# A change to a kernel

A Trainium2 kernel in raw Bass. Each change is traced through the code before it is run; then its result is given, and at the end why.

## The inputs

From the reference program:

~~~python
D_MODEL = 2048
BATCH = 1
SEQ = 256
DEPTH = 1
HEAD_DIM = 128
MIX_WIDTH = D_MODEL
N_HEADS_DIFF = MIX_WIDTH // (2 * HEAD_DIM)
N_HEADS_DIL = MIX_WIDTH // (2 * HEAD_DIM)
DIFF_QK_DIM = HEAD_DIM // 2
DIFF_WIDTH = N_HEADS_DIFF * HEAD_DIM
DIL_WIDTH = N_HEADS_DIL * HEAD_DIM
IN_COLS = 3 * DIFF_WIDTH + 3 * DIL_WIDTH
D_FF = 4 * D_MODEL
DILATION_CONFIGS = ((128, 1), (512, 4), (2048, 16))
BLOCK = 128
ROPE_THETA = 10000.0
LN_EPS = 1e-5
SUBLN_EPS = 1e-5
NEG = -1e30
DEEPNORM_ALPHA = (2.0 * DEPTH) ** 0.25
DEEPNORM_BETA = (8.0 * DEPTH) ** -0.25
kernel_name = "hymba_diffattn_dilated_sqrelu_deepnorm"
_drawn_inputs = setup_inputs
def setup_inputs(seed: int = 0) -> dict:
    key = jax.random.key(seed)
    ks = jax.random.split(key, 16)
    f32 = jnp.float32
    x = jax.random.normal(ks[0], (BATCH, SEQ, D_MODEL), f32)
    w_in = jax.random.normal(ks[1], (DEPTH, D_MODEL, IN_COLS), f32) * D_MODEL ** -0.5
    col_scale = jnp.concatenate([
        jnp.ones((2 * DIFF_WIDTH,), f32), jnp.full((DIFF_WIDTH,), DEEPNORM_BETA, f32),
        jnp.ones((2 * DIL_WIDTH,), f32), jnp.full((DIL_WIDTH,), DEEPNORM_BETA, f32)])
    w_in = w_in * col_scale
    lambda_q1 = 0.1 * jax.random.normal(ks[2], (DEPTH, DIFF_QK_DIM), f32)
    lambda_k1 = 0.1 * jax.random.normal(ks[3], (DEPTH, DIFF_QK_DIM), f32)
    lambda_q2 = 0.1 * jax.random.normal(ks[4], (DEPTH, DIFF_QK_DIM), f32)
    lambda_k2 = 0.1 * jax.random.normal(ks[5], (DEPTH, DIFF_QK_DIM), f32)
    subln_g = 1.0 + 0.02 * jax.random.normal(ks[6], (DEPTH, HEAD_DIM), f32)
    w_out = jax.random.normal(ks[7], (DEPTH, MIX_WIDTH, D_MODEL), f32) * (MIX_WIDTH ** -0.5 * DEEPNORM_BETA)
    ln1_g = 1.0 + 0.02 * jax.random.normal(ks[8], (DEPTH, D_MODEL), f32)
    ln1_b = 0.02 * jax.random.normal(ks[9], (DEPTH, D_MODEL), f32)
    w_ff1 = jax.random.normal(ks[10], (DEPTH, D_MODEL, D_FF), f32) * (D_MODEL ** -0.5 * DEEPNORM_BETA)
    w_ff2 = jax.random.normal(ks[11], (DEPTH, D_FF, D_MODEL), f32) * (D_FF ** -0.5 * DEEPNORM_BETA)
    ln2_g = 1.0 + 0.02 * jax.random.normal(ks[12], (DEPTH, D_MODEL), f32)
    ln2_b = 0.02 * jax.random.normal(ks[13], (DEPTH, D_MODEL), f32)
    return {"x": x, "w_in": w_in, "lambda_q1": lambda_q1, "lambda_k1": lambda_k1,
            "lambda_q2": lambda_q2, "lambda_k2": lambda_k2, "subln_g": subln_g,
            "w_out": w_out, "ln1_g": ln1_g, "ln1_b": ln1_b, "w_ff1": w_ff1,
            "w_ff2": w_ff2, "ln2_g": ln2_g, "ln2_b": ln2_b}
def setup_inputs(seed=0):
    import zlib
    import numpy as np
    out = dict(_drawn_inputs(seed))
    spreads = {}
    factors = {'lambda_k2': 6.302,
     'subln_g': 22.287,
     'ln1_g': 7.801,
     'ln1_b': 7.542,
     'ln2_g': 8.483,
     'ln2_b': 8.076}
    for name, (base, spread) in spreads.items():
        noise = np.random.default_rng([zlib.crc32(name.encode()), seed]).standard_normal(out[name].shape)
        drawn = base * np.exp(spread * noise) if base else spread * noise
        out[name] = __import__('jax').numpy.asarray(drawn.astype(out[name].dtype))
    for name, factor in factors.items():
        out[name] = (out[name] * factor).astype(out[name].dtype)
    return out
~~~

## The kernel

This version passes the check below. Parts that the changes do not touch are left out, as marked.

~~~python
import concourse.bass as bass
import numpy as np
from concourse import mybir
P = 128
F32 = mybir.dt.float32
F32R = mybir.dt.float32r
ALU = mybir.AluOpType
ACT = mybir.ActivationFunctionType
AX = mybir.AxisListType
SEQ, D_MODEL, D_FF, HEAD_DIM = 256, 2048, 8192, 128
TT = SEQ // P
HEADS = D_MODEL // HEAD_DIM
# ... lines 13 to 16 left out
NC = 512
CHUNKS = D_MODEL // NC
CHUNKS_FF = D_FF // NC
KU = 2
SLOTS = 4
UPH = KT // KU
GROUPS = 4
PER_GROUP = HEADS // GROUPS
IN_CHUNKS = 3 * GROUPS
U_OUT = UPH * IN_CHUNKS
U_FF1 = U_OUT + UPH * CHUNKS
TPC = NC // P
# ... lines 29 to 43 left out
IN_PLAN = []
# ... lines 45 to 47 left out
IN_UNITS = [(c, k) for c, (which, group, half) in enumerate(IN_PLAN)
            for k in range(UPH if which == 2 else KT // KQ)]
CHUNK_END = [max(u for u, (c, k) in enumerate(IN_UNITS) if c == i) for i in range(len(IN_PLAN))]
ROPE_CHUNK = [i for i, (which, group, half) in enumerate(IN_PLAN) if which < 2]
VALUE_CHUNK = [i for i, (which, group, half) in enumerate(IN_PLAN) if which == 2]
# ... lines 53 to 79 stand in the diff
TAIL = 3
LAST_PIECES = [(0, slice(0, 1024)), (0, slice(1024, 2048)), (1, slice(0, 512)),
               (1, slice(512, 1024)), (1, slice(1024, 1536)), (1, slice(1536, 1792)),
               (1, slice(1792, 2048))]
LAMBDA_INIT = 0.8 - 0.6
EPS = 1e-5
ALPHA = 2.0 ** 0.25
# ... lines 87 to 96 left out
def constant_table():
    table = np.zeros((P, T_COLS), np.float32)
    table[:, T_ID:T_ID + P] = np.eye(P, dtype=np.float32)
    for at, dim in ((T_ROPE_A, HALF_DIM), (T_ROPE_B, HEAD_DIM)):
# ... lines 101 to 104 left out
        for n, whole in enumerate((np.concatenate([cos, cos], 1), np.concatenate([-sin, sin], 1))):
# ... lines 106 to 108 left out
    count = np.zeros((SEQ, SEQ))
    for window, dilation in DILATION_CONFIGS:
        count += causal & ((t - u) % dilation == 0) & (t - u <= window)
    for at, added in ((T_MASK_A, np.where(causal, 0.0, NEG)),
                      (T_MASK_B, np.where(count > 0, np.log(np.maximum(count, 1)), NEG))):
# ... lines 114 to 118 left out
def hybrid_layer(nc, x, x_turned, w_in, lq1, lk1, lq2, lk2, subln_g, w_out, ln1_g, ln1_b, w_ff1, w_ff2,
                 ln2_g, ln2_b, table, out):
    base = -(-nc.sbuf_base // 64) * 64
    KB = 1024
    def at(name, shape, dtype, offset):
        return nc.alloc_sbuf_tensor_at(name, shape, dtype, offset=base + offset)
    w_raw = at("w_raw", [P, SLOTS, KU * NC], F32, 0)
# ... lines 126 to 132 stand in the diff
    x1T = at("x1T", [P, KT, 2, SEQ], F32R, X0)
    x1T_hi, x1T_lo = x1T[:, :, 0, :], x1T[:, :, 1, :]
    H0 = X0 + 32 * KB
    hid = at("hid", [P, 96 * KB // 4], F32R, H0)
    zeros = at("zeros", [P, P], F32, H0)
# ... lines 138 to 152 left out
    qT = at("qT", [P, 2, PER_GROUP, SEQ], F32, X0)
    kT = at("kT", [P, 2, PER_GROUP, SEQ], F32, X0 + 8 * KB)
    v_sb = at("v_sb", [P, TT, NC], F32, X0 + 16 * KB)
# ... lines 156 to 171 stand in the diff
    squares = at("squares", [P, TT, P], F32, A0 + 22 * KB)
    def part(first, n):
        return small[:, first:first + n]
    neg_max, row_sum = part(0, 4), part(4, 4)
    inv_sums = [part(8, 4), part(100, 4)]
# ... lines 177 to 182 left out
    stats = part(48, TT * CHUNKS * 6)
# ... lines 184 to 189 left out
    low_ps, high_ps = bank("low_ps", 0, 2 * TT), bank("high_ps", 4, 2 * TT)
# ... lines 191 to 196 left out
    def sem(name):
        sems[name] = nc.alloc_semaphore(name)
        return sems[name]
# ... lines 200 to 204 left out
    w_rounded, w_split, w_used = sem("w_rounded"), sem("w_split"), sem("w_used")
# ... lines 206 to 210 left out
    powers_ready, zeroed = sem("powers_ready"), sem("zeroed")
    y1_loaded, x_rounded, x_split = sem("y1_loaded"), sem("x_rounded"), sem("x_split")
    turned, turn_rounded, turn_split = sem("turned"), sem("turn_rounded"), sem("turn_split")
    proj_done, v_copied = sem("proj_done"), sem("v_copied")
    rope_terms, roped = sem("rope_terms"), sem("roped")
    low_copied, qk_summed, rotated = sem("low_copied"), sem("qk_summed"), sem("rotated")
    scores_done, masked, max_found = sem("scores_done"), sem("masked"), sem("max_found")
    exp_done, sum_inverted = sem("exp_done"), sem("sum_inverted")
    diff_scaled, combined = sem("diff_scaled"), sem("combined")
    probs_turned, probsT_copied = sem("probs_turned"), sem("probsT_copied")
    pv_done, squared = sem("pv_done"), sem("squared")
    mean_ready, root_ready, scale_ready = sem("mean_ready"), sem("root_ready"), sem("scale_ready")
    o_ready, o_turned = sem("o_ready"), sem("o_turned")
    mix_rounded, mix_split = sem("mix_rounded"), sem("mix_split")
    out_done, y1_summed, y1_stats = sem("out_done"), sem("y1_summed"), sem("y1_stats")
    moments, var_ready, std_ready = sem("moments"), sem("var_ready"), sem("std_ready")
    centred, x1_ready = sem("centred"), sem("x1_ready")
# ... lines 228 to 239 stand in the diff
    out_d = out.rearrange("b (t p) d -> p (b t) d", p=P)
    def by_unit(w):
        return w.rearrange("l (u k p) (c n) -> p (l u) k c n", k=KU, p=P, n=NC)
    w_qk_d = w_in.rearrange("l (u k p) (c n) -> p (l u) k c n", k=KQ, p=P, n=2 * P)
    w_in_d, w_out_d, w_ff1_d = by_unit(w_in), by_unit(w_out), by_unit(w_ff1)
    w_ff2_d = w_ff2.rearrange("l (t p) (h n) -> p (l t) h n", p=P, n=HALF)
    def ff1_raw(n):
        u = U_FF1 + n
        return (n % SLOTS, u // SLOTS) if n < FF1_PART else ((n + 2) % SLOTS, u // SLOTS)
# ... lines 249 to 270 stand in the diff
        g, part = i // 3, i % 3
        return 6 * (g // 2) + 2 * part + g % 2
    def load_chunk_unit(sp, w, u, row, chunk, slot, back=SLOTS):
        if u >= SLOTS:
            sp.wait_ge(w_split, u - (back - 1))
        dst = w_raw[:, slot, :].rearrange("p (k n) -> p k n", k=KU)
        sp.dma_start(dst, w[:, row, :, chunk, :]).then_inc(w_loaded[slot], 16)
    def load_in_unit(sp, u):
        c, k = IN_UNITS[u]
        which, group, half = IN_PLAN[c]
# ... lines 281 to 285 left out
        sp.dma_start(w_raw[:, u % SLOTS, :].rearrange("p (k n) -> p k n", k=KQ),
                     w_qk_d[:, k, :, 2 * chunk + half, :]).then_inc(w_loaded[u % SLOTS], 16)
    def sync_program(sp):
# ... lines 289 to 305 left out
        sp.wait_ge(w_used, U_OUT + OUT_END[1])
# ... lines 307 to 316 left out
        for q in range(PART_END):
            load_pair(sp, q)
        for i in range(*FF_PARTS[1]):
            for k in range(UPH):
                load_late_unit(sp, i, k)
# ... lines 322 to 329 stand in the diff
        for i, (tt, cols) in enumerate(LAST_PIECES):
            sp.wait_ge(y2_ready, i + 1)
            sp.dma_start(out_d[:, tt, cols], y1[:, tt, cols]).then_inc(stored, 16)
        sp.wait_ge(stored, 16 * len(LAST_PIECES))
# ... lines 334 to 340 stand in the diff
        sp.dma_start(w_raw[:, slot, :].rearrange("p (k n) -> p k n", k=KU),
                     w_ff1_d[:, k, :, i, :]).then_inc(w_loaded[slot], 16)
    def load_pair(sp, q):
        p, t = PAIRS[q]
        part, half = PASSES[p]
        first = q - (PART_END if part else 0)
        if first < 2:
# ... lines 348 to 357 stand in the diff
    def tensor_program(pe):
        def warm_up(count):
            for _ in range(count):
                pe.matmul(proj_ps[1][:, 0, 0:P], zeros[:, :], zeros[:, :], start=True, stop=True)
        def transpose_piece(i):
# ... lines 363 to 366 left out
            for t in range(TPC):
                k = c * TPC + t
                ins = pe.transpose(piece_ps[i % 4][:, t * P:(t + 1) * P],
                                   y1[:, tt, k * P:(k + 1) * P], ident_t[:, :])
            ins.then_inc(turned, 1)
        def half_products(k, home, left_hi, left_lo, acc, cols, kts, tt):
            right_hi, right_lo, slot = home
            toks = slice(tt * P, (tt + 1) * P)
            for kk in range(KU):
                t = KU * k + kk
                hi, lo = left_hi(t), left_lo(t)
# ... lines 378 to 382 left out
                ins = pe.matmul(acc[:, tt, 0:cols], lo[:, toks], right_hi[:, slot, w],
                                start=False, stop=(t == kts - 1))
            return ins
        def products(u, k, left_hi, left_lo, acc, cols, kts, free=None, tok_done=None, tts=(0, 1),
# ... lines 387 to 391 left out
            for tt in tts:
# ... lines 393 to 395 left out
                ins = half_products(k, home or (w_hi, w_lo, slot), left_hi, left_lo, acc, cols,
# ... lines 397 to 401 left out
        def tok_by_tok(unit, first, count, inside=None):
# ... lines 403 to 407 left out
        def score(h):
# ... lines 409 to 413 left out
            for m in range(maps_of(h)):
                rows = slice(m * width, (m + 1) * width)
                for tt in range(TT):
                    ins = pe.matmul(scores_ps[:, m, keys_of(tt)],
# ... lines 418 to 478 left out
        def first_unit(k):
            for kk in range(KU):
# ... lines 481 to 491 left out
                for tt in range(TT):
                    ins = pe.matmul(proj_ps[0][:, tt, :], xT_hi[:, t, tt * P:(tt + 1) * P],
# ... lines 494 to 535 left out
        after = {(1, UPH - 4): 0, (1, UPH - 2): 1}
        tok_by_tok(lambda k, tts: out_unit(UPH * (CHUNKS - 1) + k, tts), UPH - BY_TOK, BY_TOK,
                   {when: lambda i=i: transpose_piece(i) for when, i in after.items()})
        def first_ff1_unit(k, tts=(0, 1)):
            def free(tt):
                pe.wait_ge(y1_summed, TT * (CHUNKS - 2) + tt + 1)
            for tt in tts:
                pe.wait_ge(turn_split, PIECES.index((tt, KU * k // TPC)) + 1)
            products(U_FF1 + k, k, lambda t: x1T_hi[:, t, :], lambda t: x1T_lo[:, t, :], acc_ps, NC,
                     KT, free, ff1_done, tts, home=(side_hi, side_lo, k) if k < SLOTS else None)
        def turn_hidden():
            pe.wait_ge(hid_squared, 1)
            dst = scores_ps.rearrange("p b n -> p (b n)")
            for t in range(TPC):
                for tt in range(TT):
                    ins = pe.transpose(dst[:, t * SEQ + tt * P:t * SEQ + (tt + 1) * P],
                                       relu[:, tt, t * P:(t + 1) * P], ident_t[:, :])
            ins.then_inc(hid_turned, 1)
        def hidden_unit(i, k, banks):
# ... lines 555 to 564 stand in the diff
            slot = k % SLOTS
            for b in (2, 3, 0, 1) if i == 1 else range(TPC):
                if k == 0 and i == 1 and b == 0:
                    pe.wait_ge(relu_done, TT)
                for kk in range(KU):
# ... lines 570 to 581 left out
                    else:
                        of_lo()
                        ins = of_hi()
            ins.then_inc(w_used, 1)
        def three(acc, c, block, right_hi, right_lo, start, stop):
            hi, lo = hid_block(c, block, False), hid_block(c, block, True)
# ... lines 588 to 659 stand in the diff
        for i in range(1, FF_PARTS[0][1]):
            for k in range(UPH):
                hidden_unit(i, k, banks_of(i))
# ... lines 663 to 666 left out
        for i in range(*FF_PARTS[1]):
            for k in range(UPH):
                hidden_unit(i, k, banks_of(i))
        for q in range(PART_END, len(PAIRS) - TAIL):
            pair_group(q)
# ... lines 672 to 678 stand in the diff
    def scalar_program(act):
        def round_unit(u, slot, lap, back=SLOTS, units=1):
            act.wait_ge(w_loaded[slot], 16 * lap)
            if u >= SLOTS:
                act.wait_ge(w_used, u - (back - 1))
            act.activation(w_hi[:, slot, :], w_raw[:, slot, :], ACT.Copy).then_inc(w_rounded, units)
        def round_spare(n, slot, lap, hi):
            act.wait_ge(w_loaded[slot], 16 * lap)
            act.activation(hi[:, n, :], w_raw[:, slot, :], ACT.Copy).then_inc(w_rounded, 1)
        def step(n):
            round_unit(n + SLOTS, n % SLOTS, n // SLOTS + 2)
        def ahead_mlp(first, k, back=SLOTS, units=1):
            round_unit(first + (k + SLOTS), k % SLOTS, first // SLOTS + (k // SLOTS + 1),
                       back=back, units=units)
# ... lines 693 to 707 left out
        def rotate(r):
            act.wait_ge(qk_summed, r + 1)
            half = P // maps_of(PER_GROUP * (r // 4)) // 2
            for first in range(0, P, 2 * half):
                for a, b in ((first, first + half), (first + half, first)):
                    ins = act.activation(qk_rot[a:a + half, :, :], qk_sum[b:b + half, :, :], ACT.Copy)
            ins.then_inc(rotated, 1)
        def exponentials(h):
            act.wait_ge(max_found, 2 * h + 2)
            for tt in range(TT):
                for m in range(maps_of(h)):
                    i = 2 * tt + m
                    ins = act.activation(probs[:, m, keys_of(tt)], scores[:, m, keys_of(tt)], ACT.Exp,
# ... lines 721 to 725 left out
        def square_sums(h):
            act.wait_ge(pv_done, h + 1)
            act.wait_ge(sum_inverted, h + 1)
            for tt in range(TT):
                ins = act.activation(squares[:, tt, :], out_ps[:, 0, tt * P:(tt + 1) * P], ACT.Square,
# ... lines 731 to 733 left out
        def scale_output(h):
            act.wait_ge(scale_ready, h + 1)
            for tt in range(TT):
                ins = act.activation(o_sb[:, tt, :], out_ps[:, 0, tt * P:(tt + 1) * P], ACT.Copy,
# ... lines 738 to 810 left out
        def relu_first(tt):
            if tt == 0:
                act.wait_ge(ff1_done, 1)
            else:
                act.wait_ge(w_used, U_FF1 + UPH)
            act.activation(relu[:, tt, :], acc_ps[:, tt, :], ACT.Relu).then_inc(relu_done, 1)
        def round_first_hidden():
            act.wait_ge(hid_turned, 1)
            act.activation(hid_part(0, False), scores_ps.rearrange("p b n -> p (b n)"),
                           ACT.Copy).then_inc(hid_rounded, 1)
# ... lines 821 to 879 stand in the diff
        relu_first(1)
        ahead_mlp(U_FF1, UPH - 1)
        for i in range(1, FF_PARTS[0][1]):
            for k in range(UPH if i < FF_PARTS[0][1] - 1 else UPH - SLOTS):
# ... lines 884 to 888 left out
            if i < FF_PARTS[0][1] - 1:
                copy_low_part(i)
        round_pair(0)
        round_pair(1)
# ... lines 893 to 900 stand in the diff
        for i in range(*FF_PARTS[1]):
            for k in range(UPH if i < FF_PARTS[1][1] - 1 else UPH - SLOTS):
                if i > FF_PARTS[1][0] and k == 1:
                    round_hidden(i - 1)
                round_late(UPH * i + k + SLOTS)
# ... lines 906 to 920 stand in the diff
            dve.tensor_tensor(w_lo[:, slot, :], w_raw[:, slot, :], w_hi[:, slot, :].bitcast(F32),
                              ALU.subtract).then_inc(w_split, units)
        def split_spare(n, u, slot, hi):
            dve.wait_ge(w_rounded, u + 1)
            dve.tensor_tensor(spare_lo[:, n, :], w_raw[:, slot, :], hi[:, n, :].bitcast(F32),
                              ALU.subtract).then_inc(w_split, 1)
        def ahead(first, k, units=1):
            split_unit(first + (k + SLOTS), k % SLOTS, units)
        def split_x(i):
            dve.wait_ge(x_rounded, i + 1)
            hi, lo = (t[:, i * KU:(i + 1) * KU, :] for t in (xT_hi, xT_lo))
            dve.tensor_tensor(lo, x_raw[:, i * KU:(i + 1) * KU, :], hi.bitcast(F32),
                              ALU.subtract).then_inc(x_split, 1)
# ... lines 934 to 943 left out
        def rope(r):
# ... lines 945 to 948 left out
            group, half = r // 4, r // 2 % 2
# ... lines 950 to 973 left out
        def combine(h):
            inv_sum = inv_sums[h % 2]
            dve.wait_ge(sum_inverted, h + 1)
            if maps_of(h) == 1:
                for tt in range(TT):
                    ins = dve.tensor_scalar(final_probs[:, keys_of(tt)], probs[:, 0, keys_of(tt)],
# ... lines 980 to 986 left out
            for tt in range(TT):
                ins = dve.scalar_tensor_tensor(
# ... lines 989 to 992 left out
        def split_mix(h):
            dve.wait_ge(mix_rounded, h + 1)
            src, hi, lo = out_ps[:, 0, SEQ:2 * SEQ], mixT_hi[:, h, :].bitcast(F32), mixT_lo[:, h, :]
# ... lines 996 to 1055 left out
        def add_residual(n, y, acc, tok_done, end, summed, tts=(0, 1)):
            if y is y1:
                dve.wait_ge(y1_loaded, 16 * UPH)
            for tt in tts:
                if tt == 0:
# ... lines 1061 to 1076 stand in the diff
                        stats[:, tt * CHUNKS * 6:(tt + 1) * CHUNKS * 6]).then_inc(moments, 1)
        def centre(norm, tt, cols, y, gb):
            dve.wait_ge(moments, TT * norm + tt + 1)
            dve.scalar_tensor_tensor(out=y[:, tt, cols], in0=y[:, tt, cols],
                                     scalar=mean_var[:, 2 * tt:2 * tt + 1], in1=gb[:, 0, cols],
                                     op0=ALU.subtract, op1=ALU.mult).then_inc(centred, 1)
        def finish_norm(norm, count, tt, cols, y, gb, ready):
            dve.wait_ge(centred, count)
            dve.wait_ge(std_ready, TT * norm + tt + 1)
            dve.scalar_tensor_tensor(out=y[:, tt, cols], in0=y[:, tt, cols],
                                     scalar=inv_std[:, tt:tt + 1], in1=gb[:, 1, cols],
                                     op0=ALU.mult, op1=ALU.add).then_inc(ready, 1)
# ... lines 1089 to 1105 left out
        def split_piece(i):
            tt, c = PIECES[i]
            dve.wait_ge(turn_rounded, i + 1)
            where = (slice(None), slice(c * TPC, (c + 1) * TPC), slice(tt * P, (tt + 1) * P))
# ... lines 1110 to 1130 left out
        ahead(U_FF1, 0, units=SLOTS + 1)
# ... lines 1132 to 1146 left out
        def square_first():
            dve.wait_ge(relu_done, TT)
            dve.tensor_tensor(relu[:, :, :], relu[:, :, :], relu[:, :, :], ALU.mult).then_inc(
                hid_squared, 1)
        def split_first_hidden():
            dve.wait_ge(hid_rounded, 1)
# ... lines 1153 to 1264 stand in the diff
            first = tt * CHUNKS * 6 + n * 6
            dve.bn_stats(stats[:, first:first + 6], y1[:, tt, n * NC:(n + 1) * NC]).then_inc(y2_stats, 1)
        def final_moments(tt, counted):
            dve.wait_ge(y2_stats, counted)
            dve.bn_aggr(mean_var[:, 2 * tt:2 * tt + 2],
                        stats[:, tt * CHUNKS * 6:(tt + 1) * CHUNKS * 6]).then_inc(moments, 1)
# ... lines 1271 to 1282 left out
        split_pair(0)
        split_pair(1)
        square_hidden(FF_PARTS[0][1] - 1)
# ... lines 1286 to 1299 stand in the diff
            for k in range(UPH if i < FF_PARTS[1][1] - 1 else UPH - SLOTS):
                if i > FF_PARTS[1][0] and k == 1:
                    split_hidden(i - 1)
                split_late(UPH * i + k + SLOTS)
# ... lines 1304 to 1329 stand in the diff
            pieces = [cols for t, cols in LAST_PIECES if t == tt]
            if tt == 0:
                add_tail(0, 0, 2, 2, 1)
# ... lines 1333 to 1414 left out
~~~

## The check

Each version is built for the chip and then run in the instruction-level simulator with its race detector on. The run must end, and the outputs must be finite and agree with the reference within bounds. A version can fail by a data race, a semaphore race, a deadlock, NaN or inf, wrong values, a read of memory that it has not written, or a refusal by the build. The simulator fills memory that was never written with NaN and refuses most reads of bytes that still belong to an earlier tile. The race detector takes semaphore waits and drains, with what follows from them, as order. Queue order serves between TensorE's matmuls and transposes, except in the row-tile case below; on another engine it does not order a compute instruction's write after an earlier compute instruction's read, whatever the distance. It also counts as data races, when nothing orders them, two engines on one PSUM bank and 32-partition quadrant, reads included; two matmuls from different row tiles of one tiling mode into one bank and quadrant; and two Pool instructions in which different Q7 cores both read or both write the same 16 partitions, the cores being counted from each operand's start partition. A wait on an engine's compute instruction covers its earlier compute instructions. Most reads of SBUF or PSUM bytes last written under another tensor's name are refused, padding included.

## Change 1, to the kernel above

~~~diff
--- before.py
+++ after.py
@@ -53,27 +53,14 @@
 ROPE_AFTER = [CHUNK_END[i] for i in ROPE_CHUNK]
 VALUES_AFTER = [CHUNK_END[i] for i in VALUE_CHUNK]
 FF_PARTS = ((0, 7), (7, 16))
-FAST_CHUNKS = range(1, CHUNKS_FF - 1)
-BLOCKS = [11 if c in FAST_CHUNKS else 8 for c in range(CHUNKS_FF)]
-HID_AT = [2 * sum(BLOCKS[FF_PARTS[c >= FF_PARTS[0][1]][0]:c]) for c in range(CHUNKS_FF)]
+HID_AT = [2 * 2 * TPC * (c - (0 if c < FF_PARTS[0][1] else FF_PARTS[0][1])) for c in range(CHUNKS_FF)]
 HALF = D_MODEL // 2
 FF1_PART = UPH * FF_PARTS[0][1]
-def is_fast(t):
-    return t % TPC == 2 and t // TPC in FAST_CHUNKS
-def pass_order(part, half):
-    tiles = [t for c in range(*FF_PARTS[part]) for t in (TPC * c, TPC * c + 2)]
-    fast, plain = [t for t in tiles if is_fast(t)], [t for t in tiles if not is_fast(t)]
-    order = []
-    for i, t in enumerate(fast):
-        order += [plain[i], t] if (part, half) == (1, 0) else [t, plain[i]]
-    return order + plain[len(fast):]
 PASSES = [(part, half) for part in range(2) for half in range(2)]
-PAIRS = [(p, t) for p, (part, half) in enumerate(PASSES) for t in pass_order(part, half)]
+PAIRS = [(p, t) for p, (part, half) in enumerate(PASSES)
+         for t in range(TPC * FF_PARTS[part][0], TPC * FF_PARTS[part][1], 2)]
 PASS_START = [min(q for q, (of, t) in enumerate(PAIRS) if of == p) for p in range(len(PASSES))]
 PASS_END = [max(q for q, (of, t) in enumerate(PAIRS) if of == p) + 1 for p in range(len(PASSES))]
-NTH = [sum(is_fast(t) == is_fast(PAIRS[q][1]) for p, t in PAIRS[:q]) for q in range(len(PAIRS))]
-FAST_END = [sum(is_fast(t) for p, t in PAIRS[:end]) for end in PASS_END]
-PLAIN_END = [end - fast for end, fast in zip(PASS_END, FAST_END)]
 PART_END = PASS_END[1]
 PAIR_SLOT = [q % 3 if q < PART_END else (1, 0, 2)[(q - PART_END) % 3] for q in range(len(PAIRS))]
 PAIR_LAP = [PAIR_SLOT[:q].count(PAIR_SLOT[q]) + 1 for q in range(len(PAIRS))]
@@ -126,7 +113,7 @@
     w_hi = at("w_hi", [P, SLOTS, KU * NC], F32R, 16 * KB)
     w_lo = at("w_lo", [P, SLOTS, KU * NC], F32R, 32 * KB)
     relu = at("relu", [P, TT, NC], F32, 48 * KB)
-    hidden = at("hidden", [P, 11, P], F32, 48 * KB)
+    hidden = at("hidden", [P, 2 * TPC, P], F32, 48 * KB)
     small = at("small", [P, 256], F32, 53 * KB + 512)
     ident_t = at("ident_t", [P, P], F32, 54 * KB + 512)
     X0 = 55 * KB
@@ -156,16 +143,8 @@
     probs = at("probs", [P, 2, KEYS], F32, X0 + 20 * KB)
     x_raw = at("x_raw", [P, KT, SEQ], F32, A0 + 24 * KB)
     y1 = at("y1", [P, TT, D_MODEL], F32, A0 + 24 * KB)
-    E0 = H0 + 120 * KB
-    sum_raw = at("sum_raw", [P, 4 * NC], F32, E0)
-    sum_lo = at("sum_lo", [P, 4 * NC], F32R, E0)
-    sum_hi = at("sum_hi", [P, 4 * NC], F32R, H0 + 96 * KB)
-    own_hi = [at("own_hi0", [P, 3 * NC], F32R, H0 + 74 * KB), at("own_hi1", [P, 3 * NC], F32R, X0)]
-    own_lo = [at("own_lo0", [P, 3 * NC], F32R, H0 + 80 * KB),
-              at("own_lo1", [P, 3 * NC], F32R, X0 + 6 * KB)]
     more_raw = [at("more_raw0", [P, 4 * NC], F32, H0 + 86 * KB),
                 at("more_raw1", [P, 4 * NC], F32, X0 + 12 * KB)]
-    mid = at("mid", [P, 2, NC], F32, E0 + 8 * KB)
     final_probs = at("final_probs", [P, KEYS], F32, 48 * KB)
     probsT = at("probsT", [P, KEYS], F32, 48 * KB + 1536)
     o_sb = at("o_sb", [P, TT, P], F32, 48 * KB + 3072)
@@ -228,12 +207,8 @@
     ff1_done, relu_done, hid_squared = sem("ff1_done"), sem("relu_done"), sem("hid_squared")
     hid_copied, hid_summed = sem("hid_copied"), sem("hid_summed")
     hid_turned, hid_rounded, hid_split = sem("hid_turned"), sem("hid_rounded"), sem("hid_split")
-    hid_powered, hid_formed = sem("hid_powered"), sem("hid_formed")
     pair_loaded = [sem(f"pair_loaded{s}") for s in range(3)]
     plain_rounded, plain_split, plain_used = sem("plain_rounded"), sem("plain_split"), sem("plain_used")
-    fast_summed, fast_rounded = sem("fast_summed"), sem("fast_rounded")
-    fast_split, fast_used = sem("fast_split"), sem("fast_used")
-    first_copied, mid_made, low_drained = sem("first_copied"), sem("mid_made"), sem("low_drained")
     y2_summed, tail_done, tail_summed = sem("y2_summed"), sem("tail_done"), sem("tail_summed")
     y2_stats, y2_ready, stored = sem("y2_stats"), sem("y2_ready"), sem("stored")
     x_d = x.rearrange("b (t p) d -> p (b t) d", p=P)
@@ -249,22 +224,22 @@
     def banks_of(i):
         return low_ps if i % 2 else high_ps
     def hid_block(c, b, low):
-        first = (HID_AT[c] + (BLOCKS[c] if low else 0) + b) * P
+        first = (HID_AT[c] + (2 * TPC if low else 0) + b) * P
         return hid[:, first:first + P]
     def hid_part(c, low):
-        first = (HID_AT[c] + (BLOCKS[c] if low else 0)) * P
-        return hid[:, first:first + BLOCKS[c] * P]
+        first = (HID_AT[c] + (2 * TPC if low else 0)) * P
+        return hid[:, first:first + 2 * TPC * P]
     def pair_raw(q):
         s = PAIR_SLOT[q]
         if s == 2:
             return more_raw[PASSES[PAIRS[q][0]][0]][:, :]
         return w_raw[:, 2 * s:2 * s + 2, :].rearrange("p s n -> p (s n)")
-    def plain_home(n):
-        if n == PLAIN_END[-1] - 1:
-            return sum_hi[:, :], sum_lo[:, :]
-        where = slice(2 * (n % 2), 2 * (n % 2) + 2)
+    def plain_home(q):
+        where = slice(2 * (q % 2), 2 * (q % 2) + 2)
         return (w_hi[:, where, :].rearrange("p s n -> p (s n)"),
                 w_lo[:, where, :].rearrange("p s n -> p (s n)"))
+    def sums_of(p):
+        return high_ps if p % 2 else low_ps
     def maps_of(h):
         return 2 if h < N_DIFF else 1
     def in_chunk(i):
@@ -322,8 +297,7 @@
         for q in range(PART_END, len(PAIRS)):
             load_pair(sp, q)
             if q == PASS_START[3] + 12:
-                sp.wait_ge(fast_used, 3 * (FAST_END[2] + 2))
-                sp.wait_ge(plain_used, PLAIN_END[2] + 2)
+                sp.wait_ge(plain_used, PASS_END[2] + 2)
                 for n, v in enumerate((ln2_g, ln2_b)):
                     sp.dma_start(ln2_gb[:, n, :], v.partition_broadcast(P).rearrange(
                         "p l d -> p (l d)")).then_inc(gb2_loaded, 16)
@@ -334,7 +308,7 @@
     def load_late_unit(sp, i, k):
         n = UPH * i + k
         if n < FF1_PART + SLOTS:
-            sp.wait_ge(plain_split, PLAIN_END[1] - (2 if n < FF1_PART + 2 else 0))
+            sp.wait_ge(plain_split, PART_END - (1 if n < FF1_PART + 2 else 0))
         else:
             sp.wait_ge(w_split, U_FF1 + n - (SLOTS - 1))
         slot = ff1_raw(n)[0]
@@ -348,10 +322,8 @@
             sp.wait_ge(w_split, U_FF1 + UPH * FF_PARTS[part][1] - 2 + 2 * first)
         elif first == 2:
             sp.wait_ge(w_used, U_FF1 + (UPH * CHUNKS_FF if part else UPH))
-        elif is_fast(PAIRS[q - 3][1]):
-            sp.wait_ge(fast_split, 3 * (NTH[q - 3] + 1))
         else:
-            sp.wait_ge(plain_split, NTH[q - 3] + 1)
+            sp.wait_ge(plain_split, q - 2)
         for n in range(2):
             sp.dma_start(pair_raw(q)[:, n * HALF:(n + 1) * HALF],
                          w_ff2_d[:, t + n, half, :]).then_inc(pair_loaded[PAIR_SLOT[q]], 16)
@@ -555,10 +527,8 @@
             if k == 0 and i > 1:
                 if i == 2:
                     pe.wait_ge(hid_split, 1)
-                elif i == FF_PARTS[1][0]:
-                    pe.wait_ge(low_drained, 2)
-                elif i == FF_PARTS[1][0] + 1:
-                    pe.wait_ge(y2_summed, TT * 2)
+                elif i < FF_PARTS[1][0] + 2 and i >= FF_PARTS[1][0]:
+                    pe.wait_ge(y2_summed, TT * (i - FF_PARTS[1][0] + 1))
                 else:
                     pe.wait_ge(hid_summed, i - 2)
             pe.wait_ge(w_split, UPH * i + (U_FF1 + k + 1))
@@ -588,72 +558,33 @@
             pe.matmul(acc, hi, right_hi, start=start, stop=False)
             pe.matmul(acc, hi, right_lo, start=False, stop=False)
             return pe.matmul(acc, lo, right_hi, start=False, stop=stop)
-        def high_free(p):
+        def sums_free(p):
             if p in (0, 2):
-                pe.wait_ge(hid_summed, FF_PARTS[p // 2][1] - (1 if p == 0 else 2))
+                pe.wait_ge(hid_summed, FF_PARTS[p // 2][1] - 2)
+            elif p == 1:
+                pe.wait_ge(hid_summed, FF_PARTS[0][1] - 1)
             else:
-                pe.wait_ge(y2_summed, TT * p)
-        def low_free(p):
-            if p in (0, 2):
-                pe.wait_ge(hid_summed, FF_PARTS[p // 2][1] - (2 if p == 0 else 1))
-            else:
-                pe.wait_ge(low_drained, p)
-        def fast_group(q):
-            p, t = PAIRS[q]
-            part, half = PASSES[p]
-            c, g = t // TPC, NTH[q]
-            first, last = g == (FAST_END[p - 1] if p else 0), g == FAST_END[p] - 1
-            opens = q == PASS_START[p]
-            def of_sum(n):
-                cols = slice(n * NC, (n + 1) * NC)
-                return sum_hi[:, cols], sum_lo[:, cols]
-            def of_own(n):
-                cols = slice(n * NC, (n + 1) * NC)
-                return own_hi[part][:, cols], own_lo[part][:, cols]
-            if half == 0:
-                pe.wait_ge(hid_split, c + 1)
-            if first:
-                low_free(p)
-            pe.wait_ge(fast_split, 3 * g + 1)
-            three(low_ps[:, 1, :], c, 9, *of_sum(0), first, last)
-            three(low_ps[:, 2, :], c, 8, *of_sum(1), first, last).then_inc(fast_used, 1)
-            pe.wait_ge(fast_split, 3 * g + 2)
-            three(low_ps[:, 3, :], c, 10, *of_sum(2), first, last)
-            pe.wait_ge(fast_split, 3 * g + 3)
-            three(low_ps[:, 0, :], c, 4, *of_own(0), first, last)
-            if opens:
-                high_free(p)
-            three(high_ps[:, 3, :], c, 7, *of_sum(3), opens, False).then_inc(fast_used, 1)
-            three(high_ps[:, 0, :], c, 5, *of_own(1), opens, False)
-            three(high_ps[:, 1, :], c, 6, *of_own(2), opens, False).then_inc(fast_used, 1)
+                pe.wait_ge(hid_summed, CHUNKS_FF - 1)
         def plain_products(q, n, tt, half, opens, last):
             p, t = PAIRS[q]
             c, b = t // TPC, 2 * (t % TPC)
-            hi, lo = plain_home(NTH[q])
+            hi, lo = plain_home(q)
             cols = slice(n * HALF + half * NC, n * HALF + (half + 1) * NC)
-            return three(high_ps[:, 2 * tt + half, :], c, b + 2 * n + tt, hi[:, cols], lo[:, cols],
+            return three(sums_of(p)[:, 2 * tt + half, :], c, b + 2 * n + tt, hi[:, cols], lo[:, cols],
                          opens, last)
-        def plain_group(q):
+        def pair_group(q):
             p, t = PAIRS[q]
-            begun = q > PASS_START[p]
             if PASSES[p][1] == 0:
                 pe.wait_ge(hid_split, t // TPC + 1)
-            if not begun:
-                high_free(p)
-            pe.wait_ge(plain_split, NTH[q] + 1)
+            if q == PASS_START[p]:
+                sums_free(p)
+            pe.wait_ge(plain_split, q + 1)
             for n in range(2):
                 for tt in range(TT):
                     for half in range(2):
-                        fresh = not begun or (NTH[q] == (PLAIN_END[p - 1] if p else 0)
-                                              and (tt, half) == (1, 0))
-                        ins = plain_products(q, n, tt, half, fresh and n == 0,
+                        ins = plain_products(q, n, tt, half, q == PASS_START[p] and n == 0,
                                              q == PASS_END[p] - 1 and n == 1)
             ins.then_inc(plain_used, 1)
-        def pair_group(q):
-            if is_fast(PAIRS[q][1]):
-                fast_group(q)
-            else:
-                plain_group(q)
         after = {(0, 0): 2, (0, 2): 3, (0, 5): 4, (1, 0): 5, (1, 1): 6, (1, 3): 7}
         tok_by_tok(first_ff1_unit, 0, UPH,
                    {when: lambda i=i: transpose_piece(i) for when, i in after.items()})
@@ -672,7 +603,7 @@
         for tt in range(TT):
             for half in range(2):
                 for q in range(len(PAIRS) - TAIL, len(PAIRS)):
-                    pe.wait_ge(plain_split, NTH[q] + 1)
+                    pe.wait_ge(plain_split, q + 1)
                     for n in range(2):
                         ins = plain_products(q, n, tt, half, False, q == len(PAIRS) - 1 and n == 1)
                 ins.then_inc(tail_done, 1)
@@ -821,59 +752,29 @@
         def copy_low_part(i):
             act.wait_ge(w_used, UPH * i + (U_FF1 + UPH))
             act.wait_ge(hid_split, i)
-            act.activation(hidden[:, 0:2 * TPC, :].rearrange("p (k h) t -> p k (h t)", h=TT),
+            act.activation(hidden[:, :, :].rearrange("p (k h) t -> p k (h t)", h=TT),
                            banks_of(i)[:, :, SEQ:2 * SEQ], ACT.Copy).then_inc(hid_copied, 1)
         def round_hidden(i):
             act.wait_ge(hid_squared, i + 1)
-            act.activation(hid_part(i, False), hidden[:, 0:BLOCKS[i], :].rearrange("p b t -> p (b t)"),
+            act.activation(hid_part(i, False), hidden[:, :, :].rearrange("p b t -> p (b t)"),
                            ACT.Copy).then_inc(hid_rounded, 1)
         def round_late(n):
             slot, lap = ff1_raw(n)
             act.wait_ge(w_loaded[slot], 16 * lap)
             if n < FF1_PART + SLOTS:
-                act.wait_ge(plain_used, PLAIN_END[1] - (1 if n < FF1_PART + 2 else 0))
+                act.wait_ge(plain_used, PART_END - (1 if n < FF1_PART + 2 else 0))
             else:
                 act.wait_ge(w_used, U_FF1 + n - (SLOTS - 1))
             act.activation(w_hi[:, n % SLOTS, :], w_raw[:, slot, :], ACT.Copy).then_inc(w_rounded, 1)
-        def round_plain(q):
-            n = NTH[q]
+        def round_pair(q):
             part = PASSES[PAIRS[q][0]][0]
-            first = n - (PLAIN_END[1] if part else 0)
+            first = q - (PART_END if part else 0)
             act.wait_ge(pair_loaded[PAIR_SLOT[q]], 32 * PAIR_LAP[q])
-            if n == PLAIN_END[-1] - 1:
-                act.wait_ge(fast_used, 3 * FAST_END[-1] - 1)
-            elif first < 2:
+            if first < 2:
                 act.wait_ge(w_used, U_FF1 + UPH * FF_PARTS[part][1] - 2 + 2 * first)
             else:
-                act.wait_ge(plain_used, n - 1)
-            act.activation(plain_home(n)[0], pair_raw(q), ACT.Copy).then_inc(plain_rounded, 1)
-        def round_sums(q):
-            g = NTH[q]
-            act.wait_ge(fast_summed, 3 * g + 1)
-            act.activation(sum_hi[:, 0:2 * NC], sum_raw[:, 0:2 * NC], ACT.Copy).then_inc(fast_rounded, 1)
-            act.wait_ge(fast_summed, 3 * g + 3)
-            act.activation(sum_hi[:, 2 * NC:4 * NC], sum_raw[:, 2 * NC:4 * NC], ACT.Copy).then_inc(
-                fast_rounded, 1)
-        def round_own(q):
-            g, part = NTH[q], PASSES[PAIRS[q][0]][0]
-            act.wait_ge(pair_loaded[PAIR_SLOT[q]], 32 * PAIR_LAP[q])
-            if part and g == FAST_END[1]:
-                act.wait_ge(w_used, U_FF1 + UPH * CHUNKS_FF)
-            elif g:
-                act.wait_ge(fast_used, 3 * g)
-            act.activation(own_hi[part][:, :], pair_raw(q)[:, NC:4 * NC], ACT.Copy).then_inc(
-                fast_rounded, 1)
-        def round_pair(q):
-            if is_fast(PAIRS[q][1]):
-                round_sums(q)
-                round_own(q)
-            else:
-                round_plain(q)
-        def copy_first(p):
-            act.wait_ge(fast_used, 3 * FAST_END[p])
-            if p:
-                act.wait_ge(low_drained, p)
-            act.activation(mid[:, 0, :], low_ps[:, 0, :], ACT.Copy).then_inc(first_copied, 1)
+                act.wait_ge(plain_used, q - 1)
+            act.activation(plain_home(q)[0], pair_raw(q), ACT.Copy).then_inc(plain_rounded, 1)
         relu_first(0)
         for k in range(SLOTS, UPH - 1):
             ahead_mlp(U_FF1, k)
@@ -893,8 +794,6 @@
         copy_low_part(FF_PARTS[0][1] - 1)
         round_hidden(FF_PARTS[0][1] - 1)
         for q in range(2, PART_END):
-            if q in (PASS_END[0] - 1, PASS_END[1] - 1):
-                copy_first(PAIRS[q][0])
             round_pair(q)
         for n in range(FF1_PART, FF1_PART + SLOTS):
             round_late(n)
@@ -906,15 +805,11 @@
             if i < FF_PARTS[1][1] - 1:
                 copy_low_part(i)
         round_pair(PART_END)
-        round_sums(PART_END + 1)
+        round_pair(PART_END + 1)
         copy_low_part(FF_PARTS[1][1] - 1)
-        round_own(PART_END + 1)
         round_hidden(FF_PARTS[1][1] - 1)
         for q in range(PART_END + 2, len(PAIRS)):
-            if q == PASS_END[2] - 1:
-                copy_first(2)
             round_pair(q)
-        copy_first(3)
     def vector_program(dve):
         def split_unit(u, slot, units=1):
             dve.wait_ge(w_rounded, u + 1)
@@ -1061,16 +956,15 @@
                     dve.wait_ge(tok_done, n + 1)
                 else:
                     dve.wait_ge(w_used, end)
-                cols = slice(n * NC, (n + 1) * NC) if isinstance(n, int) else bass.ds(n * NC, NC)
+                cols = slice(n * NC, (n + 1) * NC)
                 dve.scalar_tensor_tensor(out=y[:, tt, cols], in0=y[:, tt, cols], scalar=ALPHA,
                                          in1=acc[:, tt, :], op0=ALU.mult,
                                          op1=ALU.add).then_inc(summed, 1)
         def tok_stats(n, tt, y, summed, stat_done):
             dve.wait_ge(summed, TT * n + tt + 1)
-            cols = slice(n * NC, (n + 1) * NC) if isinstance(n, int) else bass.ds(n * NC, NC)
+            cols = slice(n * NC, (n + 1) * NC)
             first = tt * CHUNKS * 6 + n * 6
-            where = slice(first, first + 6) if isinstance(n, int) else bass.ds(first, 6)
-            dve.bn_stats(stats[:, where], y[:, tt, cols]).then_inc(stat_done, 1)
+            dve.bn_stats(stats[:, first:first + 6], y[:, tt, cols]).then_inc(stat_done, 1)
         def tok_moments(tt, stat_done):
             dve.wait_ge(stat_done, TT * (CHUNKS - 1) + tt + 1)
             dve.bn_aggr(mean_var[:, 2 * tt:2 * tt + 2],
@@ -1153,112 +1047,40 @@
             dve.tensor_tensor(hid_part(0, True), scores_ps.rearrange("p b n -> p (b n)"),
                               hid_part(0, False).bitcast(F32), ALU.subtract).then_inc(hid_split, 1)
         def square_hidden(i):
-            whole = hidden[:, 0:2 * TPC, :].rearrange("p (k h) t -> p k (h t)", h=TT)
-            fast = i in FAST_CHUNKS
+            whole = hidden[:, :, :].rearrange("p (k h) t -> p k (h t)", h=TT)
             dve.wait_ge(hid_copied, i)
             dve.tensor_tensor(whole, banks_of(i)[:, :, 0:SEQ], whole, ALU.add).then_inc(hid_summed, 1)
             dve.wait_ge(hid_summed, i)
             dve.scalar_tensor_tensor(out=whole, in0=whole, scalar=0.0, in1=whole, op0=ALU.max,
-                                     op1=ALU.mult).then_inc(hid_powered if fast else hid_squared, 1)
-            if not fast:
-                return
-            f = FAST_CHUNKS.index(i)
-            dve.wait_ge(hid_powered, f + 1)
-            dve.tensor_tensor(hidden[:, 8:10, :], hidden[:, 5:6, :].to_broadcast([P, 2, P]),
-                              hidden[:, 4:8:3, :], ALU.subtract).then_inc(hid_formed, 1)
-            dve.wait_ge(hid_formed, 2 * f + 1)
-            dve.tensor_tensor(hidden[:, 10, :], hidden[:, 4, :], hidden[:, 9, :],
-                              ALU.subtract).then_inc(hid_formed, 1)
-            dve.wait_ge(hid_formed, 2 * f + 2)
-            dve.tensor_tensor(hidden[:, 5, :], hidden[:, 6, :], hidden[:, 10, :],
-                              ALU.subtract).then_inc(hid_squared, 1)
+                                     op1=ALU.mult).then_inc(hid_squared, 1)
         def split_hidden(i):
             dve.wait_ge(hid_rounded, i + 1)
-            dve.tensor_tensor(hid_part(i, True), hidden[:, 0:BLOCKS[i], :].rearrange("p b t -> p (b t)"),
+            dve.tensor_tensor(hid_part(i, True), hidden[:, :, :].rearrange("p b t -> p (b t)"),
                               hid_part(i, False).bitcast(F32), ALU.subtract).then_inc(hid_split, 1)
         def split_late(n):
             dve.wait_ge(w_rounded, U_FF1 + n + 1)
             slot = n % SLOTS
             dve.tensor_tensor(w_lo[:, slot, :], w_raw[:, ff1_raw(n)[0], :], w_hi[:, slot, :].bitcast(F32),
                               ALU.subtract).then_inc(w_split, 1)
-        def split_plain(q):
-            n = NTH[q]
-            hi, lo = plain_home(n)
-            dve.wait_ge(plain_rounded, n + 1)
+        def split_pair(q):
+            hi, lo = plain_home(q)
+            dve.wait_ge(plain_rounded, q + 1)
             dve.tensor_tensor(lo, pair_raw(q), hi.bitcast(F32), ALU.subtract).then_inc(plain_split, 1)
-        def sum_pair(q):
-            g, raw = NTH[q], pair_raw(q)
-            dve.wait_ge(pair_loaded[PAIR_SLOT[q]], 32 * PAIR_LAP[q])
-            if g:
-                dve.wait_ge(fast_used, 3 * g - 2)
-            dve.tensor_tensor(sum_raw[:, 0:2 * NC].rearrange("p (b n) -> p b n", b=2),
-                              raw[:, NC:3 * NC].rearrange("p (b n) -> p b n", b=2),
-                              raw[:, 0:NC].unsqueeze(1).to_broadcast([P, 2, NC]),
-                              ALU.add).then_inc(fast_summed, 1)
-            dve.wait_ge(fast_summed, 3 * g + 1)
-            if g:
-                dve.wait_ge(fast_used, 3 * g - 1)
-            dve.tensor_tensor(sum_raw[:, 2 * NC:3 * NC], sum_raw[:, 0:NC], raw[:, 2 * NC:3 * NC],
-                              ALU.add).then_inc(fast_summed, 1)
-            dve.wait_ge(fast_summed, 3 * g + 2)
-            dve.tensor_tensor(sum_raw[:, 3 * NC:4 * NC], sum_raw[:, 2 * NC:3 * NC],
-                              raw[:, 3 * NC:4 * NC], ALU.add).then_inc(fast_summed, 1)
-        def split_sums(q):
-            g = NTH[q]
-            for n in range(2):
-                cols = slice(2 * n * NC, 2 * (n + 1) * NC)
-                dve.wait_ge(fast_rounded, 3 * g + n + 1)
-                dve.tensor_tensor(sum_lo[:, cols], sum_raw[:, cols], sum_hi[:, cols].bitcast(F32),
-                                  ALU.subtract).then_inc(fast_split, 1)
-        def split_own(q):
-            g, part = NTH[q], PASSES[PAIRS[q][0]][0]
-            dve.wait_ge(fast_rounded, 3 * g + 3)
-            dve.tensor_tensor(own_lo[part][:, :], pair_raw(q)[:, NC:4 * NC],
-                              own_hi[part][:, :].bitcast(F32), ALU.subtract).then_inc(fast_split, 1)
-        def split_pair(q):
-            if is_fast(PAIRS[q][1]):
-                sum_pair(q)
-                split_sums(q)
-                split_own(q)
-            else:
-                split_plain(q)
-        def drain_low(p):
+        def add_pass(p):
             part, half = PASSES[p]
-            front = slice(half * HALF, half * HALF + NC)
-            back = slice(half * HALF + NC, (half + 1) * HALF)
-            alpha = 1.0 if part else ALPHA
-            dve.wait_ge(first_copied, p + 1)
-            dve.tensor_tensor(mid[:, 1, :], low_ps[:, 3, :], mid[:, 0, :], ALU.subtract).then_inc(
-                mid_made, 1)
-            dve.scalar_tensor_tensor(out=y1[:, 0, back], in0=y1[:, 0, back], scalar=alpha,
-                                     in1=low_ps[:, 0, :], op0=ALU.mult, op1=ALU.add)
-            dve.wait_ge(mid_made, 4 * p + 1)
-            dve.tensor_tensor(mid[:, 0, :], low_ps[:, 2, :], mid[:, 1, :], ALU.add).then_inc(mid_made, 1)
-            dve.tensor_tensor(mid[:, 1, :], low_ps[:, 1, :], mid[:, 1, :], ALU.add).then_inc(mid_made, 1)
-            dve.wait_ge(mid_made, 4 * p + 2)
-            dve.scalar_tensor_tensor(out=y1[:, 1, back], in0=y1[:, 1, back], scalar=alpha,
-                                     in1=mid[:, 0, :], op0=ALU.mult, op1=ALU.subtract)
-            dve.wait_ge(mid_made, 4 * p + 3)
-            dve.scalar_tensor_tensor(out=y1[:, :, front], in0=y1[:, :, front], scalar=alpha,
-                                     in1=mid[:, 1, :].unsqueeze(1).to_broadcast([P, TT, NC]),
-                                     op0=ALU.mult, op1=ALU.add).then_inc(mid_made, 1)
-            dve.wait_ge(mid_made, 4 * p + 4)
-            dve.tensor_tensor(y1[:, 1, front], y1[:, 1, front], low_ps[:, 2, :], ALU.add).then_inc(
-                low_drained, 1)
-        def add_high(p):
-            dve.wait_ge(low_drained, p + 1)
-            dve.wait_ge(plain_used, PLAIN_END[p])
-            cols = slice(PASSES[p][1] * HALF, (PASSES[p][1] + 1) * HALF)
+            dve.wait_ge(plain_used, PASS_END[p])
+            cols = slice(half * HALF, (half + 1) * HALF)
             for tt in range(TT):
-                dve.tensor_tensor(y1[:, tt, cols].rearrange("p (b n) -> p b n", b=2),
-                                  y1[:, tt, cols].rearrange("p (b n) -> p b n", b=2),
-                                  high_ps[:, 2 * tt:2 * tt + 2, :], ALU.add).then_inc(y2_summed, 1)
+                mine = y1[:, tt, cols].rearrange("p (b n) -> p b n", b=2)
+                dve.scalar_tensor_tensor(out=mine, in0=mine, scalar=1.0 if part else ALPHA,
+                                         in1=sums_of(p)[:, 2 * tt:2 * tt + 2, :], op0=ALU.mult,
+                                         op1=ALU.add).then_inc(y2_summed, 1)
         def add_tail(tt, first, count, done, summed):
             dve.wait_ge(tail_done, done)
             cols = slice(HALF + first * NC, HALF + (first + count) * NC)
             dve.tensor_tensor(y1[:, tt, cols].rearrange("p (b n) -> p b n", b=count),
                               y1[:, tt, cols].rearrange("p (b n) -> p b n", b=count),
-                              high_ps[:, 2 * tt + first:2 * tt + first + count, :],
+                              sums_of(3)[:, 2 * tt + first:2 * tt + first + count, :],
                               ALU.add).then_inc(tail_summed, 1)
             dve.wait_ge(tail_summed, summed)
         def final_stats(tt, n):
@@ -1286,14 +1108,12 @@
         split_pair(2)
         split_hidden(FF_PARTS[0][1] - 1)
         for q in range(3, PART_END):
-            if q in (PASS_END[0] - 1, PASS_END[1] - 1):
-                drain_low(PAIRS[q][0])
             split_pair(q)
             if q == PASS_START[1]:
-                add_high(0)
+                add_pass(0)
         for n in range(FF1_PART, FF1_PART + 2):
             split_late(n)
-        add_high(1)
+        add_pass(1)
         for n in range(FF1_PART + 2, FF1_PART + SLOTS):
             split_late(n)
         for i in range(*FF_PARTS[1]):
@@ -1304,26 +1124,20 @@
             if i < FF_PARTS[1][1] - 1:
                 square_hidden(i)
         split_pair(PART_END)
-        sum_pair(PART_END + 1)
-        split_sums(PART_END + 1)
+        split_pair(PART_END + 1)
         square_hidden(FF_PARTS[1][1] - 1)
-        split_own(PART_END + 1)
         split_pair(PART_END + 2)
         split_pair(PART_END + 3)
         split_hidden(FF_PARTS[1][1] - 1)
         for q in range(PART_END + 4, len(PAIRS)):
-            if q == PASS_END[2] - 1:
-                drain_low(2)
             split_pair(q)
             if q == PASS_START[3]:
-                add_high(2)
+                add_pass(2)
             if q == PASS_START[3] + 2:
                 dve.wait_ge(y2_summed, 3 * TT)
                 for n in range(2):
                     for tt in range(TT):
                         final_stats(tt, n)
-        drain_low(3)
-        dve.wait_ge(low_drained, 4)
         dve.wait_ge(gb2_loaded, 32)
         count = len(PIECES)
         for tt in range(TT):
~~~

### Trace

1. The hunks, in diff order.
- Tables: `FAST_CHUNKS`, `BLOCKS`, `pass_order` and `NTH` go. `HID_AT` becomes 16 blocks per chunk, and `PAIRS` runs in tile order.
- SBUF: `hidden` shrinks to 8 blocks. `sum_*`, `own_*` and `mid` go.
- Semaphores: the `hid_powered`, `hid_formed`, `fast_*`, `first_copied`, `mid_made` and `low_drained` families go.
- Helpers: `hid_block`, `hid_part` and `plain_home(q)` change, and `sums_of(p)` is new.
- Loads: the `ln2_gb` gate, `load_late_unit` and `load_pair` now count `plain_*` by pair.
- TensorE: the bank gate in `hidden_unit` changes, and `sums_free` and `pair_group` replace the fast and plain groups. The tail counts by `q`.
- ScalarE: `copy_low_part`, `round_hidden`, `round_late` and `round_pair` change, and `copy_first` goes.
- VectorE: slices are simplified. `square_hidden`, `split_pair`, `add_pass` and `add_tail` change, and the drains go. The closing order is adjusted.

2. Tables. TPC = 4, UPH = 8, CHUNKS_FF = 16. Part 0 has tiles 0 to 26, 14 pairs per pass; part 1 has tiles 28 to 62, 18 pairs per pass. `PASS_START` is 0, 14, 28, 46, `PASS_END` is 14, 28, 46, 64, and `PART_END` is 28. Each pair holds two tiles, so tile 26 also covers 27. `HID_AT` for c=7 is 0 and for c=15 is 128; the last block ends at 144 of 192. That is 72 KB, below `more_raw0` at 86 KB, so that raw pair is not overlaid.

3. Do the hidden blocks keep their meaning? `hidden` has 8 blocks, block 2k+tt. `plain_products` uses `b + 2 * n + tt` with b = 0 or 4, reaching block 7 at most. The high and low parts each take 8 blocks. The index agrees with the `(k h) t` view.

4. Weight homes at the phase turns. Pair 26 lies in `w_hi` slots 0,1 and pair 27 in slots 2,3. `round_late(56)` and `(57)` write slots 0,1 after `plain_used` 27, so pair 26 is done; 58 and 59 wait for 28. The raw slots for 56,57 are 2,3, last held by pair 25 (`PAIR_SLOT` 1), and the load waits `plain_split` 27. The raw slots for 58,59 are 0,1, held by pair 27, and the load waits 28. Going back, pair 28 waits `w_used` U_FF1+126, which frees slots 0,1; its raw slots 2,3 wait `w_split` U_FF1+126. Pair 29 waits +128 for slots 2,3. A middle pair, q=30, waits `plain_used` 29, so pair 28 is finished. Its load waits w_used +128 before it overwrites x1T. These close.

5. Load recycling within a part: pair q reuses the slot of q-3 and waits `plain_split` q-2, which is the count after pair q-3 is split. The split itself waited for the rounding, so both readers are covered.

6. Can the new order deadlock? ScalarE does pairs 0 and 1, the copy and rounding of chunk 6, then pair 2, which waits `plain_used` 1. TensorE's group 0 needs `hid_split` 1 and `hid_summed` 5, both earlier. `add_pass(0)` follows `split_pair(14)` and waits `plain_used` 14, which TensorE reaches with pairs 0 to 13 already split. `y2_summed` reaches 2, 4, 6; chunk 7 waits 2, chunk 8 waits 4, and the statistics wait 6. No cycle appears.

7. PSUM banks at the first part. `banks_of(i)` gives low_ps (banks 0-3) for odd chunks and high_ps (4-7) for even ones. Chunk 5 is low and chunk 6 high. Pass 0 writes `sums_of(0)` = low after `hid_summed` 5, the increment of chunk 5's VectorE read, which itself followed `hid_copied` 5. Pass 1 writes high after `hid_summed` 6. Both gates fit their banks.

8. The return to chunks: chunk 7 goes into low after `y2_summed` 2, that is after pass 0 (low) is drained. Chunk 8 goes into high after 4, when pass 1 (high) is drained. Both close.

9. PSUM banks at the second part. Chunk 14 is high and chunk 15 is low. `sums_of(2)` is low_ps, the banks of chunk 15. `sums_free(2)` takes the branch `if p in (0, 2)` and waits `FF_PARTS[1][1] - 2` = 14. That count comes from `square_hidden(14)`, which reads high_ps. Is chunk 15's content protected by another wait? Group 28 also waits `hid_split` 28//4+1 = 8, long passed, and `plain_split` 29.

10. What does `plain_split` 29 carry? VectorE issues `split_pair(PART_END)`, `split_pair(PART_END + 1)`, then `square_hidden(15)`; the increment to 29 comes from the first. ScalarE issues `round_pair(28)`, `round_pair(29)`, then `copy_low_part(15)`. So 29 is reached before either reader of chunk 15's low banks and implies neither. `copy_low_part(15)` waits `w_used` U_FF1+128, the same point at which TensorE becomes free to start group 28.

11. The accesses themselves. ScalarE reads `banks_of(15)[:, :, SEQ:2 * SEQ]` in all four low banks, and VectorE then reads columns 0 to 255 there. Group 28 issues `three(sums_of(2)[:, 2 * tt + half, :], ..., start=True)` over all 512 columns of the same banks and all quadrants. On TensorE nothing between the last `hidden_unit(15, 7, ...)` and `pair_group(28)` waits for `hid_copied` 15 or `hid_summed` 15. The Trainium skill's PSUM page says another engine's access to a bank and quadrant in use must be guarded by semaphore, and that colliding reads return wrong data. Here the hidden values could also be overwritten before they are read.

12. Pass 3 writes high after `hid_summed` 15, stronger than chunk 14 needs. The two part-1 gates therefore fit the opposite banks from those `sums_of` names.

13. The `ln2_gb` gate now waits `plain_used` 48, two pairs into pass 3, both of chunk 7. The address of `ln2_gb` is left out, so whether chunk 8's blocks lie under it is not decided here.

14. New operands: `add_pass` has one PSUM input and one SBUF input, legal on VectorE, with matching [P, 2, 512] views. `hidden[:, :, :]` is complete before each read.

15. Weighing: homes, raw slots, hidden layout and part 0 close. The write of pass 2 into banks 0-3 against the two reads of chunk 15 has no ordering on any schedule. The forecast is a data race reported there, ahead of any comparison of values.

Verdict before the run: it fails with a data race (chance of passing: 3 in 100).

### Result

The version failed with a data race.

~~~text
PsumBankConflict: PSUM bank conflict (core 0): Activation READ(low_ps) and the earlier PE WRITE(low_ps) both use PSUM bank 0, partitions 0-31, and nothing orders them: the earlier instruction is PE instruction #4703 and engine Activation is only synchronized with PE instructions through #4690.
Prior Instruction I-6079 :  PE Matmult out=[dt.float32@low_ps_set:[[2048, 128], [1, 512]]] in=[dt.float32r@w_hi_50_set+1024:[[4096, 128], [1, 512]], dt.float32r@hid_57_set+256:[[24576, 128], [1, 128]]] start_tensor_calc=False stop_tensor_calc=False tile_size=(128, 128) tile_position=(0, 0) 
Current Instruction I-8268 : ACT Activation wait:S[hid_split]>=15 out=[dt.float32@hidden_53_set:[[1024, 128], [1, 1024]]] in=[dt.float32@low_ps_set+256:[[2048, 128], [512, 4], [1, 256]], 0, 1, 0] func=ActivationFunctionType.Copy  update:S[hid_copied]++1
~~~

## Trying a fix

Steps 9 to 11 found it: PE #4703 is pass 2's write to `low_ps` bank 0, I-8268 is `copy_low_part(15)`, ordered only through #4690. `sums_of` needs pass 2 high, pass 3 low. Separately, three tail pairs share two homes, and `round_pair(63)` awaits an unreachable `plain_used` 62; `TAIL` needs 2.

~~~diff
--- before.py
+++ after.py
@@ -65,5 +65,5 @@
 PAIR_SLOT = [q % 3 if q < PART_END else (1, 0, 2)[(q - PART_END) % 3] for q in range(len(PAIRS))]
 PAIR_LAP = [PAIR_SLOT[:q].count(PAIR_SLOT[q]) + 1 for q in range(len(PAIRS))]
-TAIL = 3
+TAIL = 2
 LAST_PIECES = [(0, slice(0, 1024)), (0, slice(1024, 2048)), (1, slice(0, 512)),
                (1, slice(512, 1024)), (1, slice(1024, 1536)), (1, slice(1536, 1792)),
@@ -240,5 +240,5 @@
                 w_lo[:, where, :].rearrange("p s n -> p (s n)"))
     def sums_of(p):
-        return high_ps if p % 2 else low_ps
+        return high_ps if p in (1, 2) else low_ps
     def maps_of(h):
         return 2 if h < N_DIFF else 1
~~~

Pass 2 enters high_ps after `hid_summed` 14, pass 3 enters low_ps after 15, so both gates fit. With two tail pairs `plain_used` reaches 62, pair 63 is rounded, and pairs 62 and 63 hold separate homes. The `ln2_gb` load also follows `plain_split` 56, which carries `plain_used` 54, so chunks 7 to 10 are free. Left-out uses of `TAIL` or the banks are the remaining risk. Chance of passing: 88 in 100.

The patched version passed the check.

The pass confirms the two lines together: the bank race is gone and the run ends. Neither line was run alone, so the deadlock that `TAIL` = 2 removes rests on the recount; the patched version was not run on a chip. The patch cures both faults. Pass 2 still overlaps chunk 15's readers, but pair 61 leaves the tail. By the code, the race could also be removed by having pass 2 wait for `hid_summed` 15. The deadlock could also be removed by a third home for pair 63 whose rounding waits for a count that is reached. The wait of pass 2 for `hid_summed` 15 was not run.

## Why change 1 failed

The rule, in the message and on the Trainium skill's PSUM page, is that two engines' accesses to one bank and quadrant must be ordered. Before the change `low_free` waited `hid_summed` 15 before pass 2 wrote `low_ps`, and `high_free` waited 14.

The second rule is that a wait must not ask for more than its increments can reach before it. Before the change the last plain pair had `sum_hi` and `sum_lo` as its home, and its rounding waited for `fast_used`.

A chip would be harmed: the page gives collision errors and wrong reads, and chunk 15's sums could be overwritten (not run).

The trace in hindsight. Steps 9 to 11 decided it, and the message confirms them. Step 6 is false where it says "No cycle appears". `round_pair(63)` waits `plain_used` 62, but only `pair_group` increments it, and its last loop stops before `len(PAIRS) - TAIL` = 61, so the count ends at 61. The tail's first accumulation then waits `plain_split` 64 for ever: a deadlock behind the race, which no run showed by itself. Step 4 tested a middle pair and not this last trip, so "homes" among what step 15 closes is false too. Step 13 left `ln2_gb` open, and its address stays left out. The patched version keeps that gate and the hidden layout, and the check found no fault there.

To carry over. When accumulators are reassigned to other PSUM banks, match each pass's gate to the chunk last read from those banks. When a specialised home is removed, recompute the last trip's wait against the highest count its semaphore reaches.
